# Moving the gated down-projection bias products, and their accumulation into the totals, from inside the first expert unit to after it

A Trainium2 kernel in raw Bass, reviewed for correctness before it was run.

## The reference

~~~python
import math
import jax, jax.numpy as jnp
from jax import lax
import numpy as np
D_MODEL = 1024
BATCH = 1
SEQ = 256
DEPTH = 1
DEC_BATCH = 8
DEC_SEQ = 8
PAST_LEN = 2048
PAGE_SIZE = 128
D_MIX = D_MODEL
CONV_W = D_MIX // 2
CONV_GROUPS = 8
CONV_K = 3
LRU_W = D_MIX - CONV_W
LRU_HEADS = 8
LRU_HEAD_DIM = LRU_W // LRU_HEADS
LRU_CONV_K = 4
LRU_C = 8.0
N_EXPERTS = 32
TOP_K = 4
D_FF = D_MODEL
SWIGLU_LIMIT = 7.0
SWIGLU_ALPHA = 1.702
MOE_BLOCK = 128
LN_EPS = 1e-5
RMS_EPS = 1e-6
DEEPNORM_ALPHA = (2.0 * DEPTH) ** 0.25
DEEPNORM_BETA = (8.0 * DEPTH) ** -0.25
IN_COLS = 3 * CONV_W + 2 * LRU_W
kernel_name = "hybrid_conv_rglru_moe_decoder_step"
def _layer_norm(x, g, b):
    xf = x.astype(jnp.float32)
    mu = jnp.mean(xf, axis=-1, keepdims=True)
    var = jnp.mean(jnp.square(xf - mu), axis=-1, keepdims=True)
    y = (xf - mu) * lax.rsqrt(var + LN_EPS) * g.astype(jnp.float32) + b.astype(jnp.float32)
    return y.astype(x.dtype)
def _rms_norm(x, g):
    xf = x.astype(jnp.float32)
    y = xf * lax.rsqrt(jnp.mean(jnp.square(xf), axis=-1, keepdims=True) + RMS_EPS) * g.astype(jnp.float32)
    return y.astype(x.dtype)
def _causal_dwconv(u, buf, w):
    k = w.shape[0]
    s = u.shape[1]
    full = jnp.concatenate([buf.astype(u.dtype), u], axis=1)
    y = full[:, 0:s] * w[0]
    for j in range(1, k):
        y = y + full[:, j:j + s] * w[j]
    return y, full[:, -(k - 1):]
def _lin_comb(left, right):
    a1, b1 = left
    a2, b2 = right
    return a1 * a2, a2 * b1 + b2
def _rg_lru(xr, h0, wa, ba, wi, bi, lam):
    bsz, s, _ = xr.shape
    xh = xr.reshape(bsz, s, LRU_HEADS, LRU_HEAD_DIM)
    r = jax.nn.sigmoid(jnp.einsum('bshi,hij->bshj', xh, wa).reshape(bsz, s, LRU_W) + ba)
    i = jax.nn.sigmoid(jnp.einsum('bshi,hij->bshj', xh, wi).reshape(bsz, s, LRU_W) + bi)
    log_a = (-LRU_C * r.astype(jnp.float32)) * jax.nn.softplus(-lam.astype(jnp.float32))
    a = jnp.exp(log_a)
    mult = jnp.sqrt(-jnp.expm1(2.0 * log_a))
    bvals = (xr * i).astype(jnp.float32) * mult
    a_cum, b_cum = lax.associative_scan(_lin_comb, (a, bvals), axis=1)
    h = a_cum * h0.astype(jnp.float32)[:, None, :] + b_cum
    return h.astype(xr.dtype), h[:, -1].astype(xr.dtype)
def _mixer(x, buf_a, buf_b, h0, w_in, conv_a_w, conv_b_w, conv_b_b,
           lru_wa, lru_ba, lru_wi, lru_bi, lru_lambda, gn_a, gn_b, w_out):
    u = x @ w_in
    xa, gate_b, gate_c, xl, gl = jnp.split(u, [CONV_W, 2 * CONV_W, 3 * CONV_W, 3 * CONV_W + LRU_W], axis=-1)
    ya, new_a = _causal_dwconv(gate_c * xa, buf_a, conv_a_w)
    ya = gate_b * ya
    xc, new_b = _causal_dwconv(xl, buf_b, conv_b_w)
    xc = xc + conv_b_b
    h, h_last = _rg_lru(xc, h0, lru_wa, lru_ba, lru_wi, lru_bi, lru_lambda)
    yb = h * jax.nn.gelu(gl)
    mix = jnp.concatenate([_rms_norm(ya, gn_a), _rms_norm(yb, gn_b)], axis=-1) @ w_out
    return mix, new_a, new_b, h_last
def _moe(x, router_w, router_b, wg, bg, wu, bu, wd, bd):
    shp = x.shape
    xt = x.reshape(-1, D_MODEL)
    t = xt.shape[0]
    logits = (xt @ router_w + router_b).astype(jnp.float32)
    top_v, top_i = lax.top_k(logits, TOP_K)
    gate = jax.nn.softmax(top_v, axis=-1)
    n_assign = t * TOP_K
    flat_e = top_i.reshape(-1)
    flat_tok = jnp.repeat(jnp.arange(t, dtype=jnp.int32), TOP_K)
    flat_w = gate.reshape(-1)
    order = jnp.argsort(flat_e)
    sorted_e = flat_e[order]
    counts = jnp.bincount(flat_e, length=N_EXPERTS)
    padded = (counts + MOE_BLOCK - 1) // MOE_BLOCK * MOE_BLOCK
    start = jnp.cumsum(counts) - counts
    pend = jnp.cumsum(padded)
    pstart = pend - padded
    rank = jnp.arange(n_assign, dtype=jnp.int32) - start[sorted_e]
    dest = pstart[sorted_e] + rank
    n_blocks = -(-n_assign // MOE_BLOCK) + N_EXPERTS
    p = n_blocks * MOE_BLOCK
    tok_buf = jnp.full((p,), t, dtype=jnp.int32).at[dest].set(flat_tok[order])
    w_buf = jnp.zeros((p,), jnp.float32).at[dest].set(flat_w[order])
    block_start = jnp.arange(n_blocks, dtype=jnp.int32) * MOE_BLOCK
    block_expert = jnp.minimum(jnp.searchsorted(pend, block_start, side='right'), N_EXPERTS - 1)
    x_pad = jnp.concatenate([xt, jnp.zeros((1, D_MODEL), xt.dtype)], axis=0)
    xb = x_pad[tok_buf].reshape(n_blocks, MOE_BLOCK, D_MODEL)
    def expert_block(args):
        xblk, e = args
        g = xblk @ wg[e] + bg[e]
        up = xblk @ wu[e] + bu[e]
        g = jnp.minimum(g, SWIGLU_LIMIT)
        up = jnp.clip(up, -SWIGLU_LIMIT, SWIGLU_LIMIT)
        glu = g * jax.nn.sigmoid(SWIGLU_ALPHA * g)
        return ((up + 1.0) * glu) @ wd[e] + bd[e]
    yb = lax.map(expert_block, (xb, block_expert))
    out = jnp.zeros((t + 1, D_MODEL), jnp.float32).at[tok_buf].add(
        yb.reshape(p, D_MODEL).astype(jnp.float32) * w_buf[:, None])
    return out[:t].astype(x.dtype).reshape(shp)
def _layer(x, buf_a, buf_b, h0, w_in, conv_a_w, conv_b_w, conv_b_b, lru_wa, lru_ba, lru_wi, lru_bi,
           lru_lambda, gn_a, gn_b, w_out, ln1_g, ln1_b, router_w, router_b,
           exp_w_gate, exp_b_gate, exp_w_up, exp_b_up, exp_w_down, exp_b_down, ln2_g, ln2_b):
    mix, new_a, new_b, h_last = _mixer(x, buf_a, buf_b, h0, w_in, conv_a_w, conv_b_w, conv_b_b,
                                       lru_wa, lru_ba, lru_wi, lru_bi, lru_lambda, gn_a, gn_b, w_out)
    x = _layer_norm(DEEPNORM_ALPHA * x + mix, ln1_g, ln1_b)
    ff = _moe(x, router_w, router_b, exp_w_gate, exp_b_gate, exp_w_up, exp_b_up, exp_w_down, exp_b_down)
    x = _layer_norm(DEEPNORM_ALPHA * x + ff, ln2_g, ln2_b)
    return x, new_a, new_b, h_last
def setup_inputs(seed: int = 0) -> dict:
    key = jax.random.key(seed)
    ks = jax.random.split(key, 32)
    f32 = jnp.float32
    nrm = lambda k, shp, sc: jax.random.normal(k, shp, f32) * sc
    a0 = jax.random.uniform(ks[12], (DEPTH, LRU_W), f32, 0.9, 0.999)
    return {
        "x_prompt": nrm(ks[0], (BATCH, SEQ, D_MODEL), 1.0),
        "x_sample": nrm(ks[1], (DEC_BATCH, DEC_SEQ, D_MODEL), 1.0),
        "state_conv_a": nrm(ks[2], (DEPTH, DEC_BATCH, CONV_K - 1, CONV_W), 1.0),
        "state_conv_b": nrm(ks[3], (DEPTH, DEC_BATCH, LRU_CONV_K - 1, LRU_W), 1.0),
        "state_lru_h": nrm(ks[4], (DEPTH, DEC_BATCH, LRU_W), 0.5),
        "w_in": nrm(ks[5], (DEPTH, D_MODEL, IN_COLS), D_MODEL ** -0.5),
        "conv_a_w": nrm(ks[6], (DEPTH, CONV_K, CONV_W), CONV_K ** -0.5),
        "conv_b_w": nrm(ks[7], (DEPTH, LRU_CONV_K, LRU_W), LRU_CONV_K ** -0.5),
        "conv_b_b": nrm(ks[8], (DEPTH, LRU_W), 0.02),
        "lru_wa": nrm(ks[9], (DEPTH, LRU_HEADS, LRU_HEAD_DIM, LRU_HEAD_DIM), LRU_HEAD_DIM ** -0.5),
        "lru_ba": nrm(ks[10], (DEPTH, LRU_W), 0.1),
        "lru_wi": nrm(ks[11], (DEPTH, LRU_HEADS, LRU_HEAD_DIM, LRU_HEAD_DIM), LRU_HEAD_DIM ** -0.5),
        "lru_bi": nrm(ks[13], (DEPTH, LRU_W), 0.1),
        "lru_lambda": jnp.log(a0) - jnp.log1p(-a0),
        "gn_a": 1.0 + nrm(ks[14], (DEPTH, CONV_W), 0.02),
        "gn_b": 1.0 + nrm(ks[15], (DEPTH, LRU_W), 0.02),
        "w_out": nrm(ks[16], (DEPTH, D_MIX, D_MODEL), DEEPNORM_BETA * D_MIX ** -0.5),
        "ln1_g": 1.0 + nrm(ks[17], (DEPTH, D_MODEL), 0.02),
        "ln1_b": nrm(ks[18], (DEPTH, D_MODEL), 0.02),
        "router_w": nrm(ks[19], (DEPTH, D_MODEL, N_EXPERTS), D_MODEL ** -0.5),
        "router_b": nrm(ks[20], (DEPTH, N_EXPERTS), 0.01),
        "exp_w_gate": nrm(ks[21], (DEPTH, N_EXPERTS, D_MODEL, D_FF), D_MODEL ** -0.5),
        "exp_b_gate": nrm(ks[22], (DEPTH, N_EXPERTS, D_FF), 0.02),
        "exp_w_up": nrm(ks[23], (DEPTH, N_EXPERTS, D_MODEL, D_FF), D_MODEL ** -0.5),
        "exp_b_up": nrm(ks[24], (DEPTH, N_EXPERTS, D_FF), 0.02),
        "exp_w_down": nrm(ks[25], (DEPTH, N_EXPERTS, D_FF, D_MODEL), DEEPNORM_BETA * D_FF ** -0.5),
        "exp_b_down": nrm(ks[26], (DEPTH, N_EXPERTS, D_MODEL), 0.02),
        "ln2_g": 1.0 + nrm(ks[27], (DEPTH, D_MODEL), 0.02),
        "ln2_b": nrm(ks[28], (DEPTH, D_MODEL), 0.02),
    }
def reference(x_prompt, x_sample, state_conv_a, state_conv_b, state_lru_h,
              w_in, conv_a_w, conv_b_w, conv_b_b, lru_wa, lru_ba, lru_wi, lru_bi, lru_lambda,
              gn_a, gn_b, w_out, ln1_g, ln1_b, router_w, router_b,
              exp_w_gate, exp_b_gate, exp_w_up, exp_b_up, exp_w_down, exp_b_down, ln2_g, ln2_b):
    xp = x_prompt
    xs = x_sample
    pa, pb, ph, sa, sb, sh = [], [], [], [], [], []
    for l in range(DEPTH):
        w = (w_in[l], conv_a_w[l], conv_b_w[l], conv_b_b[l], lru_wa[l], lru_ba[l], lru_wi[l], lru_bi[l],
             lru_lambda[l], gn_a[l], gn_b[l], w_out[l], ln1_g[l], ln1_b[l], router_w[l], router_b[l],
             exp_w_gate[l], exp_b_gate[l], exp_w_up[l], exp_b_up[l], exp_w_down[l], exp_b_down[l],
             ln2_g[l], ln2_b[l])
        zb_a = jnp.zeros((xp.shape[0], CONV_K - 1, CONV_W), xp.dtype)
        zb_b = jnp.zeros((xp.shape[0], LRU_CONV_K - 1, LRU_W), xp.dtype)
        zh = jnp.zeros((xp.shape[0], LRU_W), xp.dtype)
        xp, na, nb, nh = _layer(xp, zb_a, zb_b, zh, *w)
        pa.append(na); pb.append(nb); ph.append(nh)
        xs, na, nb, nh = _layer(xs, state_conv_a[l], state_conv_b[l], state_lru_h[l], *w)
        sa.append(na); sb.append(nb); sh.append(nh)
    prompt_conv_a = jnp.stack(pa)
    prompt_conv_b = jnp.stack(pb)
    prompt_lru_h = jnp.stack(ph)
    sample_conv_a = jnp.stack(sa)
    sample_conv_b = jnp.stack(sb)
    sample_lru_h = jnp.stack(sh)
    return (xp, xs, prompt_conv_a, prompt_conv_b, prompt_lru_h, sample_conv_a, sample_conv_b, sample_lru_h)
_drawn_inputs = setup_inputs
def setup_inputs(seed=0):
    import zlib
    import numpy as np
    out = dict(_drawn_inputs(seed))
    spreads = {}
    factors = {'gn_a': 3.496,
     'gn_b': 3.107,
     'exp_b_gate': 8.0,
     'exp_b_up': 8.0,
     'exp_b_down': 6.406,
     'ln2_g': 9.642,
     'ln2_b': 8.505,
     'router_b': 3.718}
    for name, (base, spread) in spreads.items():
        noise = np.random.default_rng([zlib.crc32(name.encode()), seed]).standard_normal(out[name].shape)
        drawn = base * np.exp(spread * noise) if base else spread * noise
        out[name] = __import__('jax').numpy.asarray(drawn.astype(out[name].dtype))
    for name, factor in factors.items():
        out[name] = (out[name] * factor).astype(out[name].dtype)
    return out
~~~

## The kernel before

This version passed the check below.

Parts that the change does not touch are left out, as marked.

~~~python
import math
from contextlib import ExitStack
import concourse.bass as bass
from concourse import mybir
P = 128
D = 1024
CH = D // P
SEQ = 256
NB, DS = 8, 8
T = SEQ + NB * DS
TILES = [(0, 128), (128, 128), (256, 64)]
CW = 512
CT = CW // P
HIST = 3
SEG = HIST + DS
S0 = HIST + SEQ
FW = S0 + NB * SEG
OW = FW - HIST
NE, TOPK = 32, 4
UT = 64
MAXU = NE + T * TOPK // UT
TABW = MAXU + 2
HALF = D // 2
SLOTW = 4 * D
NSLOT = 6
ALPHA = 2.0 ** 0.25
LIMIT, SWISH = 7.0, 1.702
LN_EPS, RMS_EPS = 1e-5, 1e-6
LRU_C = 8.0
GELU_A, GELU_B = 0.044715, math.sqrt(2.0 / math.pi)
ROW_WA, ROW_WB, ROW_CB, ROW_BA, ROW_BI, ROW_LAM, ROW_GA, ROW_GB = 0, 3, 7, 8, 9, 10, 11, 12
ROW_SA, ROW_SB, ROW_H0, ROWS = 13, 29, 53, 61
OUT_PA, OUT_PB, OUT_PH, OUT_SA, OUT_SB, OUT_SH, OUTS = 0, 2, 5, 6, 22, 46, 54
IN_GROUPS = [(3, 3), (4, 4), (2, 5), (0, 3), (1, 4)]
LRU_BANKS = [(4, 5), (6, 1), (0, 0)]
CONV_BANKS = [(2, 3), (4, 5), (0, 0)]
LOGIT_BANKS = [1, 7, 3]
SUM_BANKS = [(5, 6), (7, 4), (2, 2)]
SUM_ORDER = (0, 1, 2)
PRIOR = [0, 0, 0, 3, 2, 2]
FIRST_BANKS = (4, 5, 6, 7)
NORM_ORDER = (0, 2, 1)
def hybrid_layer(nc, a):
    fp32, bf16 = mybir.dt.float32, mybir.dt.bfloat16
    i32, u32 = mybir.dt.int32, mybir.dt.uint32
    ALU, ACT, AX = mybir.AluOpType, mybir.ActivationFunctionType, mybir.AxisListType
    with ExitStack() as ctx:
        def sb(name, shape, dt=fp32):
            return ctx.enter_context(nc.sbuf_tensor(name, shape, dt))
        def sem(name):
            return ctx.enter_context(nc.semaphore(name))
# ... lines 52 to 80 left out
        AREA = 15600
# ... lines 82 to 150 left out
        bank = [ctx.enter_context(nc.psum_tensor(f"bank{i}", [P, 512], fp32)) for i in range(8)]
        S = {n: sem(n) for n in (
# ... lines 153 to 163 left out
            "gate_done gate_free up_done up_free sig_done glu_ok hid_ok "
            "member_ok gathered rows_ok xu_psum xu_ok hu_psum hu_ok y_done y_ok "
            "gated_ok spread_psum spread_ok combined total_ok "
            "ln2_centred ln2_var ln2_rstd ln2_norm out_dma dve_step act_step pool_step").split()}
        slot_loaded = [sem(f"slot_loaded{i}") for i in range(NSLOT)]
# ... lines 169 to 256 left out
        def _(pool):
# ... lines 258 to 274 left out
            g.tensor_copy(iota_s[:, :], iota_i[:, 0:UT]).then_inc(S["consts_ok"], 1)
            g.tensor_scalar(unit_steps[:, :], iota_i[:, 1:T // UT], UT, None, ALU.mult).then_inc(S["consts_ok"], 1)
            pool.wait_ge(S["consts_ok"], 5)
            settle(g.iota(iota_i[:, 0:TABW], pattern=[[UT, TABW]], base=1, channel_multiplier=0))
# ... lines 279 to 319 left out
        def _(act):
# ... lines 321 to 458 left out
            with act.Fori(0, n_unit) as u:
# ... lines 460 to 465 left out
                act.wait_ge(S["spread_psum"], u + 1)
                s_.copy(spread, bank[5][:, 0:T]).then_inc(S["spread_ok"], 1)
                act.wait_ge(S["xu_psum"], u + 2)
                s_.copy(xTu, bank[3][:, :]).then_inc(S["xu_ok"], 1)
                act.wait_ge(S["y_done"], u + 1)
                s_.copy(y_rows, bank[2][:, :]).then_inc(S["y_ok"], 1)
            for t, (t0, n) in enumerate(TILES):
                act.wait_ge(S["ln2_var"], t + 1)
# ... lines 474 to 479 left out
        def _(dve):
# ... lines 481 to 510 left out
            dve.wait_ge(S["lam_exp"], 1)
            v.tensor_scalar(w, q, 1.0, None, ALU.add).then_inc(S["lam_w"], 1)
            dve.wait_ge(S["lam_w"], 1)
            settle(v.tensor_scalar(d, w, -1.0, None, ALU.add))
            settle(v.tensor_scalar(rec, d, 1e-30, None, ALU.max))
            settle(v.reciprocal(rec, rec))
            settle(v.tensor_tensor(rec, rec, q, ALU.mult))
            settle(v.tensor_scalar(extra, d, 0.0, None, ALU.is_equal))
            settle(v.tensor_tensor(extra, extra, q, ALU.mult))
            dve.wait_ge(S["lam_ln"], 1)
# ... lines 521 to 523 left out
            settle(v.tensor_tensor(res, res, extra, ALU.add))
            v.tensor_scalar(lam8[:, 0, :], res, -LRU_C, None, ALU.mult)
            v.tensor_scalar(lam8[:, 1, :], res, LRU_C, None, ALU.mult).then_inc(S["lam_ok"], 1)
            dve.wait_ge(S["hist_ok"], CT)
            dve.wait_ge(S["pads_ok"], 1)
# ... lines 529 to 590 left out
            def conv_a_tile(j):
                dve.wait_ge(S["cv_ok"], 2 * (j + 1))
                settle(v.tensor_scalar(conv_a[:, j, :], cv_pad[:, j, 1:1 + OW], chan[:, j, ROW_WA:ROW_WA + 1],
                                       None, ALU.mult))
                for k in range(1, 3):
                    last = v.scalar_tensor_tensor(conv_a[:, j, :], cv_pad[:, j, 1 + k:1 + k + OW],
# ... lines 597 to 640 left out
                add_product(t, [bank[i] for i in LRU_BANKS[t]], 0, "lru_left")
                if t == 0:
                    dve.wait_ge(S["rmsa_psum"], 1)
                    inv_rms_in(3, "rmsa_in")
            dve.wait_ge(S["rmsa_ok"], 1)
            def moments(src, t, n, s):
                v.bn_stats(stats[0:n, t, 0:6], src[0:n, t, 0:512])
                settle(v.bn_stats(stats[0:n, t, 6:12], src[0:n, t, 512:1024]))
                settle(v.bn_aggr(mean_var[0:n, t, :], stats[0:n, t, :].rearrange("p (a b) -> p a b", b=6)))
                settle(v.tensor_scalar(rstd[0:n, t:t + 1], mean_var[0:n, t, 1:2], LN_EPS, None, ALU.add))
                v.reciprocal(rstd[0:n, t:t + 1], rstd[0:n, t:t + 1]).then_inc(S[s], 1)
            def offset(t):
                v.scalar_tensor_tensor(shift[:, t:t + 1], mean_var[:, t, 0:1], -1.0, rstd[:, t:t + 1],
                                       ALU.mult, ALU.mult).then_inc(S["shift_ok"], 1)
            def affine(dst, t, n, centred, count, root, s, order):
                v.scalar_tensor_tensor(dst[0:n, t, :], dst[0:n, t, :], mean_var[0:n, t, 0:1], ln_g[0:n, :],
                                       ALU.subtract, ALU.mult).then_inc(S[centred], 1)
                dve.wait_ge(S[centred], count)
                dve.wait_ge(S[root], order.index(t) + 1)
                v.scalar_tensor_tensor(dst[0:n, t, :], dst[0:n, t, :], rstd[0:n, t:t + 1], ln_b[0:n, :],
                                       ALU.mult, ALU.add).then_inc(s, 1)
            dve.wait_ge(S["ln1_in"], 32)
            def residual(t):
                n, i = TILES[t][1], NORM_ORDER.index(t)
                dve.wait_ge(S["out_psum"], i + 1)
                dve.wait_ge(S["lru_left"], 3)
                add_product(t, [bank[i] for i in CONV_BANKS[t]], 3, "resid_ok")
                dve.wait_ge(S["resid_ok"], i + 1)
                moments(x, t, n, "var_ok")
            def best_experts(t):
                n = P
                dve.wait_ge(S["logit_psum"], NORM_ORDER.index(t) + 1)
                settle(v.tensor_tensor(logits[0:n, t, :], bank[LOGIT_BANKS[t]][0:n, 0:NE], router_b[0:n, :], ALU.add))
                settle(v.max(top_v[0:n, t, :], logits[0:n, t, :]))
                v.tensor_scalar(gsum[0:n, t:t + 1], top_v[0:n, t, 0:1], -1.0, None, ALU.mult).then_inc(S["top_ok"], 1)
                settle(v.max_index(top_i[0:n, t, :].bitcast(u32), top_v[0:n, t, :], logits[0:n, t, :]))
                settle(v.tensor_copy(top_f[0:n, t, :], top_i[0:n, t, 0:TOPK].bitcast(u32)))
                hot = onehot[0:n, t, :].rearrange("p (k e) -> p k e", e=NE)
                settle(v.tensor_tensor(hot, iota_e[0:n, :].unsqueeze(1).to_broadcast([n, TOPK, NE]),
                                       top_f[0:n, t, :].unsqueeze(2).to_broadcast([n, TOPK, NE]), ALU.is_equal))
                settle(v.reduce_sum(chosen_f[0:n, t, :], hot.rearrange("p k e -> p e k"), AX.X))
                v.tensor_copy(chosen[0:n, t, :], chosen_f[0:n, t, :]).then_inc(S["chosen_ok"], 1)
            def normed_gates(t):
                n = P
                dve.wait_ge(S["exp_ok"], NORM_ORDER.index(t) + 1)
                settle(v.reciprocal(gsum[0:n, 3 + t:4 + t], gsum[0:n, 3 + t:4 + t]))
                settle(v.tensor_scalar(gates[0:n, t, :], gates[0:n, t, :], gsum[0:n, 3 + t:4 + t], None, ALU.mult))
            residual(0)
            dve.wait_ge(S["states_ok"], 1)
            settle(v.memset(ends[:, 0:1], 0.0))
            dve.wait_ge(S["rstd_ok"], 1)
            offset(0)
            for i, t in enumerate(NORM_ORDER[1:]):
                residual(t)
                affine(x, t, TILES[t][1], "centred_ok", i + 1, "rstd_ok", x1_ok[t], NORM_ORDER)
            dve.wait_ge(S["router_in"], 32)
            for t in NORM_ORDER:
                best_experts(t)
            def members(dst, where, u):
                for t in range(3):
                    last = v.tensor_scalar(dst[:, t, :], iota_s[:, :], unit_base[:, u], where(t),
                                           ALU.add, ALU.is_equal)
                last.then_inc(S["member_ok"], 1)
            dve.wait_ge(S["rank_psum"], 1)
            rank = bank[6][:, 0:3 * NE].rearrange("p (t e) -> p t e", e=NE)
            settle(v.scalar_tensor_tensor(first_place[:, :], rank[:, :, 0], 1.0, chosen_f[:, :, 0], ALU.add, ALU.mult))
            members(first_member, lambda t: first_place[:, t:t + 1], slice(0, 1))
            counts = bank[6][:, 3 * NE:4 * NE]
            settle(v.tensor_tensor(more, counts.unsqueeze(2).to_broadcast([P, NE, T // UT - 1]),
                                   unit_steps[:, :].unsqueeze(1).to_broadcast([P, NE, T // UT - 1]), ALU.is_gt))
            settle(v.reduce_sum(n_more, more, AX.X))
            settle(v.tensor_tensor_scan(ends[:, 1:NE + 1], n_more, ones[:, 0:NE], 0.0, ALU.add, ALU.add))
            v.tensor_copy(units_through[:, :], ends[0:1, 1:NE + 1])
            v.tensor_scalar(last_unit[:, :], ends[0:1, NE:NE + 1], -1.0, None, ALU.add)
            v.tensor_scalar(ended, ends[:, 1:NE + 1], part_1[:, 0:1], None, ALU.is_lt)
            settle(v.scalar_tensor_tensor(pos, ends[:, 0:NE].unsqueeze(1).to_broadcast([P, 3, NE]), float(UT),
                                          rank, ALU.mult, ALU.add))
            v.reduce_sum(expert_col, ended, AX.X).then_inc(S["expert_col_ok"], 1)
            settle(v.scalar_tensor_tensor(place, pos, 1.0, chosen_f, ALU.add, ALU.mult))
            def gated_members(src, e):
                for t in range(3):
                    last = v.tensor_scalar(gated[:, t, :].rearrange("p (h s) -> p h s", h=2),
                                           src[:, t, :].unsqueeze(1).to_broadcast([P, 2, UT]),
                                           gate_of[:, t, e], None, ALU.mult)
                last.then_inc(S["gated_ok"], 1)
            for t in range(3):
                normed_gates(t)
            picks = picked.rearrange("p t (k e) -> p t k e", e=NE)
            settle(v.tensor_tensor(picks, onehot.rearrange("p t (k e) -> p t k e", e=NE),
                                   gates.unsqueeze(3).to_broadcast([P, 3, TOPK, NE]), ALU.mult))
            settle(v.reduce_sum(gate_of, picks.rearrange("p t k e -> p t e k"), AX.X))
            dve.wait_ge(S["member_ok"], 1)
            gated_members(first_member, slice(0, 1))
            dve.wait_ge(S["expert_psum"], 1)
            v.tensor_scalar(unit_expert[:, :], bank[7][0:1, 0:TABW], float(NE - 1), None, ALU.min)\
                .then_inc(S["tab_ok"], 1)
            dve.wait_ge(S["tab_ok"], 1)
            dve.wait_ge(S["scaled_ok"], 3)
            dve.sem_inc(S["gate_free"], 1)
            dve.wait_ge(S["gathered"], 1)
            v.memset(x_parts[UT:P, 7, :], 0.0).then_inc(S["low_zero"], 1)
            for t in range(2):
                dve.wait_ge(S["hi_ok"], t + 1)
                settle(v.tensor_tensor(x[:, t, :], x[:, t, :], x_parts[:, 3 * t, :], ALU.subtract))
                settle(v.tensor_copy(x_parts[:, 3 * t + 1, :], x[:, t, :]))
                v.tensor_tensor(x_parts[:, 3 * t + 2, :], x[:, t, :], x_parts[:, 3 * t + 1, :], ALU.subtract)\
                    .then_inc(S["parts_ok"], 1)
            dve.wait_ge(S["hi_ok"], 3)
            settle(v.tensor_tensor(x[0:UT, 2, :], x[0:UT, 2, :], x_parts[0:UT, 6, :], ALU.subtract))
            settle(v.tensor_copy(x_parts[0:UT, 7, :], x[0:UT, 2, :]))
            settle(v.tensor_copy(x_parts[UT:P, 6, :], x_parts[0:UT, 7, :]))
            v.tensor_tensor(x_parts[0:UT, 7, :], x[0:UT, 2, :], x_parts[0:UT, 7, :], ALU.subtract)\
                .then_inc(S["parts_ok"], 1)
            n_last = dve.value_load(last_unit[0:1, 0:1], min_val=NE - 1, max_val=MAXU - 1)
            def add_results(u, order, then=None):
                for i, t in enumerate(order):
                    n = TILES[t][1]
                    dve.wait_ge(S["combined"], u * 3 + (i + 1))
                    for h_ in range(2):
                        b = bank[SUM_BANKS[t][h_]]
                        src = b[0:n, :] if t < 2 else b[UT * h_:UT * h_ + UT, :]
                        cols = slice(h_ * HALF, (h_ + 1) * HALF)
                        last = v.tensor_tensor(total[0:n, t, cols], src, total[0:n, t, cols], ALU.add)
                    last.then_inc(S["total_ok"], 1)
                    if then:
                        dve.wait_ge(S["total_ok"], u * 3 + (i + 1))
                        then(t)
            def unit(u, next_expert, next_unit):
                dve.wait_ge(S["gate_done"], u + 1)
                v.tensor_scalar(g_min, bank[0][:, :], LIMIT, None, ALU.min).then_inc(S["gate_free"], 1)
                dve.wait_ge(S["gated_ok"], u + 1)
                members(member, lambda t: place[:, t, next_expert], next_unit)
                dve.wait_ge(S["sig_done"], u + 1)
                v.tensor_tensor(g_min, g_min, sig, ALU.mult).then_inc(S["glu_ok"], 1)
                dve.wait_ge(S["up_done"], u + 1)
                v.tensor_scalar(up_clip, bank[1][:, :], LIMIT, -LIMIT, ALU.min, ALU.max).then_inc(S["up_free"], 1)
                dve.wait_ge(S["up_free"], u + 1)
                dve.wait_ge(S["glu_ok"], u + 1)
                v.scalar_tensor_tensor(hid, up_clip, 1.0, g_min, ALU.add, ALU.mult).then_inc(S["hid_ok"], 1)
                dve.wait_ge(S["gu_bias_used"], u + 1)
                v.tensor_copy(bias_sel[:, :], four_ident[0:3 * NE, next_expert].to_broadcast([3 * NE, UT]))\
                    .then_inc(S["sel_ok"], 1)
                dve.wait_ge(S["spread_psum"], u + 1)
                dve.wait_ge(S["member_ok"], u + 2)
                gated_members(member, next_expert)
            add_results(0, SUM_ORDER)
            second = dve.value_load(unit_expert[0:1, 1:2], min_val=0, max_val=NE - 1)
            unit(0, bass.ds(second, 1), slice(1, 2))
            with dve.Fori(0, n_last) as before:
                e = dve.value_load(unit_expert[0:1, bass.ds(before + 2, 1)], min_val=0, max_val=NE - 1)
                add_results(before + 1, SUM_ORDER)
                unit(before + 1, bass.ds(e, 1), bass.ds(before + 2, 1))
            dve.wait_ge(S["ln2_in"], 32)
            def second_norm(t):
                moments(total, t, TILES[t][1], "ln2_var")
                if t == 0:
                    dve.wait_ge(S["ln2_rstd"], 1)
                    offset(0)
                else:
                    affine(total, t, TILES[t][1], "ln2_centred", t, "ln2_rstd", ln2_ok[t], (0, 1, 2))
            add_results(n_last + 1, (0, 1, 2), then=second_norm)
        @block.tensor
        def _(pe):
            mm = nc.tensor.matmul
            pe.wait_ge(S["ident_ok"], 1)
            for t, (t0, n) in enumerate(TILES):
                pe.wait_ge(x_in[t], 16)
                for c in range(CH):
                    b, col = 2 * t + c // 4, (c % 4) * n
                    last = nc.tensor.transpose(bank[b][:, col:col + n], x[0:n, t, c * P:(c + 1) * P],
                                               ident[0:n, 0:n])
                last.then_inc(S["xt_psum"], 1)
            pe.wait_ge(S["xt_dve"], 3)
            pe.wait_ge(S["xt_act"], 3)
            def by_channel():
                pe.wait_ge(S["params_in"], 16 * 11)
                for j in range(CT):
                    last = nc.tensor.transpose(bank[3][:, j * 64:j * 64 + ROWS], params[:, j * P:(j + 1) * P],
                                               ident[0:ROWS, 0:ROWS])
                last.then_inc(S["chan_psum"], 1)
            def gate_products(j):
                pe.wait_ge(S["xc_ok"], j + 1)
                if j:
                    pe.wait_ge(S["sig_ok"], j)
                mm(bank[4][:, 0:OW], wa_bd[:, j, :], xc[:, j, :], start=True, stop=True)
                mm(bank[5][:, 0:OW], wi_bd[:, j, :], xc[:, j, :], start=True, stop=True)\
                    .then_inc(S["gates_psum"], 1)
            def sum_squares(col, ok, s):
                pe.wait_ge(S[ok], 1)
                for t, (t0, n) in enumerate(TILES):
                    last = mm(bank[7][0:n, col + t:col + t + 1], sq_sum[:, col // 3, t0:t0 + n], ones[:, 0:1],
                              start=True, stop=True)
                last.then_inc(S[s], 1)
            seen = [0] * NSLOT
            first_slot = IN_GROUPS[0][1]
            seen[first_slot] = 1
            w = ring[:, first_slot, :].rearrange("p (c n) -> p c n", n=CW)
            for c in range(CH):
                pe.wait_ge(first_rows[c] if c < CH - 1 else slot_loaded[first_slot], 16)
                for j in range(CT):
                    last = mm(bank[FIRST_BANKS[j]][:, 0:T], w[:, c, j * P:(j + 1) * P], xT[:, c, :],
                              start=c == 0, stop=c == CH - 1)
                    if c == CH - 1:
                        last.then_inc(S["proj_done"], 1)
                if c == 3:
                    by_channel()
            freed = {2: ("gl_ok", 1), 3: ("c_ok", 1), 4: ("cv_ok", 2)}
            for gi, (g, s) in enumerate(IN_GROUPS):
                if gi == 0:
                    continue
                seen[s] += 1
                w = ring[:, s, :].rearrange("p (c n) -> p c n", n=CW)
                for j in range(CT):
                    if j == 0:
                        pe.wait_ge(slot_loaded[s], 16 * seen[s])
                    if gi == 1 and j == 3:
                        pe.wait_ge(S["chan_ok"], 1)
                    if gi > 1:
                        name, per = freed[gi]
                        pe.wait_ge(S[name], per * (j + 1))
                    for c in range(CH):
                        last = mm(bank[j][:, 0:T], w[:, c, j * P:(j + 1) * P], xT[:, c, :],
                                  start=c == 0, stop=c == CH - 1)
                    last.then_inc(S["proj_done"], 1)
                    if gi == 2:
                        if j == 0:
                            pe.wait_ge(S["gatew_in"], 64)
                        gate_products(j)
                    if gi == 4 and j == 1:
                        pe.wait_ge(S["consts_ok"], 6)
                        sum_squares(0, "sqb_ok", "rmsb_psum")
            def out_product(t, banks, grp, s):
                t0, n = TILES[t]
                sides = [(h_, c) for h_ in range(2) for c in range(CT)] if t < 2 else \
                    [(h_, c) for c in range(CT) for h_ in range(2)]
                for h_, c in sides:
                    out = bank[banks[h_]][0:n, :] if t < 2 else bank[banks[h_]][UT * h_:UT * h_ + UT, :]
                    last = mm(out, mixT[:, grp * CT + c, t0:t0 + n], slot(s)[:, c, h_ * 512:(h_ + 1) * 512],
                              start=c == 0, stop=c == CT - 1, skip_group_check=t == 2)
                return last
            pe.wait_ge(S["yb_ok"], 1)
            pe.wait_ge(slot_loaded[5], 32)
            pe.wait_ge(S["sig_ok"], CT)
            for t in range(3):
                if t:
                    pe.wait_ge(S["bank_dve"], CT)
                    pe.wait_ge(S["plain_ok"], CT)
                if t == 1:
                    sum_squares(3, "sqa_ok", "rmsa_psum")
                out_product(t, LRU_BANKS[t], 1, 5).then_inc(S["lru_psum"], 1)
            pe.wait_ge(slot_loaded[3], 48)
            for i, t in enumerate(NORM_ORDER):
                if i:
                    pe.wait_ge(S["lru_left"], 3)
                out_product(t, CONV_BANKS[t], 0, 3).then_inc(S["out_psum"], 1)
            def states_rows():
                pe.wait_ge(S["states_ok"], 1)
                for j in range(CT):
                    last = nc.tensor.transpose(bank[6][0:OUTS, j * P:(j + 1) * P], states[:, j, 0:OUTS],
                                               ident[:, :])
                last.then_inc(S["states_psum"], 1)
            pe.wait_ge(S["router_in"], 32)
            pe.wait_ge(S["four_ok"], 1)
            def x1t(t):
                t0, n = TILES[t]
                pe.wait_ge(x1_ok[t], 1)
                for c in range(CH):
                    b, col = ((2, 4)[t] + c // 4, (c % 4) * P) if t < 2 else (0, c * n)
                    last = nc.tensor.transpose(bank[b][:, col:col + n], x[0:n, t, c * P:(c + 1) * P],
                                               ident[0:n, 0:n])
                last.then_inc(S["x1t_psum"], 1)
            def router(t):
                t0, n = TILES[t]
                pe.wait_ge(S["x1t_act"], NORM_ORDER.index(t) + 1)
                for c in range(CH):
                    j = c % 4
                    last = mm(bank[LOGIT_BANKS[t]][j * NE:(j + 1) * NE, 0:n], router_w[:, c, :], xT[:, c, t0:t0 + n],
                              start=c < 4, stop=c >= 4, tile_position=(0, j * NE), skip_group_check=True)
                last.then_inc(S["part_psum"], 1)
            def logit_sum(t):
                pe.wait_ge(S["part_ok"], NORM_ORDER.index(t) + 1)
                mm(bank[LOGIT_BANKS[t]][:, 0:NE], logit_part[:, t, :], four_ident[:, :], start=True, stop=True)\
                    .then_inc(S["logit_psum"], 1)
            first, second, third = NORM_ORDER
            x1t(first)
            router(first)
            x1t(second)
            logit_sum(first)
            router(second)
            logit_sum(second)
            states_rows()
            x1t(third)
            router(third)
            logit_sum(third)
            pe.wait_ge(S["states_sb"], 1)
            pe.wait_ge(S["chosen_ok"], 3)
            for t, (t0, n) in enumerate(TILES):
                for t2 in range(t):
                    mm(bank[6][:, t * NE:(t + 1) * NE], ones_bf[:, :], chosen[:, t2, :],
                       start=t2 == 0, stop=False)
                before_it = earlier_bf[:, :] if t < 2 else earlier_twice[:, :, :].rearrange("p a n -> p (a n)")
                mm(bank[6][:, t * NE:(t + 1) * NE], before_it, chosen[0:n, t, :],
                   start=t == 0, stop=True)
            for t, (t0, n) in enumerate(TILES):
                last = mm(bank[6][:, 3 * NE:4 * NE], ones_bf[0:n, :], chosen[0:n, t, :],
                          start=t == 0, stop=t == 2)
            last.then_inc(S["rank_psum"], 1)
            def gather():
                for k in range(8):
                    for side in range(2):
                        last = mm(bank[3][side * UT:(side + 1) * UT, :], member[:, k // 3, :],
                                  x_parts[:, k, side * HALF:(side + 1) * HALF], start=k == 0, stop=k == 7,
                                  skip_group_check=True)
                last.then_inc(S["gathered"], 1)
            def first_gather():
                for t, (t0, n) in enumerate(TILES):
                    for side in range(2):
                        last = mm(bank[3][side * UT:(side + 1) * UT, :], first_member[0:n, t, :],
                                  x[0:n, t, side * HALF:(side + 1) * HALF], start=t == 0, stop=t == 2,
                                  skip_group_check=True)
                last.then_inc(S["gathered"], 1)
            def transposed(b, src, s):
                for c in range(4):
                    last = nc.tensor.transpose(bank[b][:, c * P:(c + 1) * P],
                                               src.rearrange("p (k c) -> p c k", c=4)[:, c, :], ident[:, :])
                last.then_inc(S[s], 1)
            pe.wait_ge(S["member_ok"], 1)
            first_gather()
            pe.wait_ge(S["expert_col_ok"], 1)
            mm(bank[7][0:1, 0:TABW], expert_col[0:TABW, :], ident[0:TABW, 0:TABW], start=True, stop=True)\
                .then_inc(S["expert_psum"], 1)
            pe.wait_ge(S["rows_ok"], 1)
            transposed(3, x_rows, "xu_psum")
            pe.wait_ge(S["gated_ok"], 1)
            for t, (t0, n) in enumerate(TILES):
                last = nc.tensor.transpose(bank[5][0:NE, t0:t0 + n], gate_of[0:n, t, :], ident[0:n, 0:n])
            last.then_inc(S["gates_T_psum"], 1)
            pe.wait_ge(S["tab_ok"], 1)
            n_last = pe.value_load(last_unit[0:1, 0:1], min_val=NE - 1, max_val=MAXU - 1)
            def product(b, m, left, s, e, between=None):
                for hf in range(2):
                    pe.wait_ge(slot_loaded[2 * m + hf], e * 16 + 16 * (PRIOR[2 * m + hf] + 1))
                    w = slot(2 * m + hf)
                    for c in range(4):
                        lhsT = left[:, c * P + hf * UT:c * P + hf * UT + UT]
                        end = hf == 1 and c == 3
                        for side in range(2):
                            last = mm(bank[b][side * UT:(side + 1) * UT, :], lhsT,
                                      w[:, c, side * HALF:(side + 1) * HALF],
                                      start=m == 2 and hf == 0 and c == 0, stop=end, skip_group_check=True)
                    if hf == 0:
                        last.then_inc(half_used[m], 1)
                        if between:
                            between()
                last.then_inc(S[s], 1)
            def biased(b, m):
                for side in range(2):
                    last = mm(bank[b][side * UT:(side + 1) * UT, :], bias_sel[:, :],
                              bias_parts[:, m, side * HALF:(side + 1) * HALF], start=True, stop=False, skip_group_check=True)
                return last
            def gated_biases():
                pe.wait_ge(S["down_bias_in"], 16)
                pe.wait_ge(S["gates_T_ok"], 1)
                for t in SUM_ORDER:
                    t0, n = TILES[t]
                    for h_ in range(2):
                        b = bank[SUM_BANKS[t][h_]]
                        last = mm(b[0:n, :] if t < 2 else b[UT * h_:UT * h_ + UT, :], gates_T[:, t0:t0 + n],
                                  down_bias[:, 2 * h_:2 * h_ + 2, :], start=True, stop=True, skip_group_check=True)
                    last.then_inc(S["combined"], 1)
            def combine(u, order):
                pe.wait_ge(S["spread_ok"], u + 1)
                pe.wait_ge(S["y_ok"], u + 1)
                for t in order:
                    t0, n = TILES[t]
                    for h_ in range(2):
                        b = bank[SUM_BANKS[t][h_]]
                        last = mm(b[0:n, :] if t < 2 else b[UT * h_:UT * h_ + UT, :],
                                  spread[UT * h_:UT * h_ + UT, t0:t0 + n], y_rows[UT * h_:UT * h_ + UT, :],
                                  start=True, stop=True, skip_group_check=True)
                    last.then_inc(S["combined"], 1)
            def unit(u, e, results):
                pe.wait_ge(S["xu_ok"], u + 1)
                pe.wait_ge(S["sel_ok"], u + 1)
                pe.wait_ge(S["gate_free"], u + 1)
                biased(0, 0)
                product(0, 0, xTu, "gate_done", e, between=results)
                biased(1, 1).then_inc(S["gu_bias_used"], 1)
                product(1, 1, xTu, "up_done", e)
                pe.wait_ge(S["parts_ok"], 3)
                pe.wait_ge(S["low_zero"], 1)
                pe.wait_ge(S["member_ok"], u + 2)
                gather()
                pe.wait_ge(S["total_ok"], u * 3 + 3)
                pe.wait_ge(S["gated_ok"], u + 1)
                for t, (t0, n) in enumerate(TILES):
                    last = nc.tensor.transpose(bank[5][:, t0:t0 + n], gated[0:n, t, :], ident[0:n, 0:n])
                last.then_inc(S["spread_psum"], 1)
                pe.wait_ge(S["hid_ok"], u + 1)
                transposed(4, hid, "hu_psum")
                pe.wait_ge(S["rows_ok"], u + 2)
                transposed(3, x_rows, "xu_psum")
                pe.wait_ge(S["hu_ok"], u + 1)
                product(2, 2, hTu, "y_done", e)
            pe.wait_ge(S["bias_split"], 1)
            unit(0, 0, gated_biases)
            with pe.Fori(0, n_last) as before:
                e = pe.value_load(unit_expert[0:1, bass.ds(before + 1, 1)], min_val=0, max_val=NE - 1)
                unit(before + 1, e, lambda: combine(before, SUM_ORDER))
            combine(n_last, (0, 1, 2))
_INS = ["x_prompt", "x_sample", "state_conv_a", "state_conv_b", "state_lru_h", "w_in", "conv_a_w", "conv_b_w",
        "conv_b_b", "lru_wa", "lru_ba", "lru_wi", "lru_bi", "lru_lambda", "gn_a", "gn_b", "w_out", "ln1_g", "ln1_b",
        "router_w", "router_b", "exp_w_gate", "exp_b_gate", "exp_w_up", "exp_b_up", "exp_w_down", "exp_b_down",
        "ln2_g", "ln2_b"]
_OUTS = [("y_prompt", (1, SEQ, D)), ("y_sample", (NB, DS, D)), ("prompt_conv_a", (1, 1, 2, CW)),
         ("prompt_conv_b", (1, 1, 3, CW)), ("prompt_lru_h", (1, 1, CW)), ("sample_conv_a", (1, NB, 2, CW)),
         ("sample_conv_b", (1, NB, 3, CW)), ("sample_lru_h", (1, NB, CW))]
def kernel(**inputs):
    import numpy as np
    import concourse.bacc as bacc
    from concourse.bass_utils import run_bass_kernel_spmd
    nc = bacc.Bacc("TRN2", target_bir_lowering=False, num_devices=1)
    arrays, args = {}, {}
    for name in _INS:
        v = np.ascontiguousarray(inputs[name])
        arrays[f"in_{name}"] = v
        args[name] = nc.dram_tensor(f"in_{name}", v.shape, mybir.dt.from_np(v.dtype), kind="ExternalInput").ap()
    for name, shape in _OUTS:
        args[name] = nc.dram_tensor(f"out_{name}", shape, mybir.dt.float32, kind="ExternalOutput").ap()
    hybrid_layer(nc, args)
    r = run_bass_kernel_spmd(nc, [arrays], core_ids=[0])
    return tuple(r.results[0][f"out_{name}"] for name, _ in _OUTS)
~~~

## The change

The gated down-projection biases are a one-time contribution to the totals. They used to run between the two halves of unit 0's gate product, where they needed the bias DMA and the transposed gates early. The change issues them once unit 0 is complete, and the vector engine adds them just before its loop, so the first unit reaches its expert products sooner. Waits on the spread copy and the `y_rows` copy protect the PSUM banks that the bias products now share with unit 0, and the unit's wait on earlier results is skipped when there are none.

~~~diff
--- before.py
+++ after.py
@@ -782,11 +782,11 @@
                     .then_inc(S["sel_ok"], 1)
                 dve.wait_ge(S["spread_psum"], u + 1)
                 dve.wait_ge(S["member_ok"], u + 2)
                 gated_members(member, next_expert)
-            add_results(0, SUM_ORDER)
             second = dve.value_load(unit_expert[0:1, 1:2], min_val=0, max_val=NE - 1)
             unit(0, bass.ds(second, 1), slice(1, 2))
+            add_results(0, SUM_ORDER)
             with dve.Fori(0, n_last) as before:
                 e = dve.value_load(unit_expert[0:1, bass.ds(before + 2, 1)], min_val=0, max_val=NE - 1)
                 add_results(before + 1, SUM_ORDER)
                 unit(before + 1, bass.ds(e, 1), bass.ds(before + 2, 1))
@@ -1000,10 +1000,13 @@
                 return last
             def gated_biases():
                 pe.wait_ge(S["down_bias_in"], 16)
                 pe.wait_ge(S["gates_T_ok"], 1)
+                pe.wait_ge(S["spread_ok"], 1)
                 for t in SUM_ORDER:
                     t0, n = TILES[t]
+                    if t == 2:
+                        pe.wait_ge(S["y_ok"], 1)
                     for h_ in range(2):
                         b = bank[SUM_BANKS[t][h_]]
                         last = mm(b[0:n, :] if t < 2 else b[UT * h_:UT * h_ + UT, :], gates_T[:, t0:t0 + n],
                                   down_bias[:, 2 * h_:2 * h_ + 2, :], start=True, stop=True, skip_group_check=True)
@@ -1030,9 +1033,10 @@
                 pe.wait_ge(S["parts_ok"], 3)
                 pe.wait_ge(S["low_zero"], 1)
                 pe.wait_ge(S["member_ok"], u + 2)
                 gather()
-                pe.wait_ge(S["total_ok"], u * 3 + 3)
+                if results:
+                    pe.wait_ge(S["total_ok"], u * 3 + 3)
                 pe.wait_ge(S["gated_ok"], u + 1)
                 for t, (t0, n) in enumerate(TILES):
                     last = nc.tensor.transpose(bank[5][:, t0:t0 + n], gated[0:n, t, :], ident[0:n, 0:n])
                 last.then_inc(S["spread_psum"], 1)
@@ -1042,9 +1046,10 @@
                 transposed(3, x_rows, "xu_psum")
                 pe.wait_ge(S["hu_ok"], u + 1)
                 product(2, 2, hTu, "y_done", e)
             pe.wait_ge(S["bias_split"], 1)
-            unit(0, 0, gated_biases)
+            unit(0, 0, None)
+            gated_biases()
             with pe.Fori(0, n_last) as before:
                 e = pe.value_load(unit_expert[0:1, bass.ds(before + 1, 1)], min_val=0, max_val=NE - 1)
                 unit(before + 1, e, lambda: combine(before, SUM_ORDER))
             combine(n_last, (0, 1, 2))
~~~

## The check

The check is the build for the chip, then a run in the instruction-level simulator with its race detector on. The run must end, and the outputs must be finite and agree with the reference within bounds. The ways it can end:

A. it passes
B. a data race: two accesses to the same memory (SBUF, PSUM or DRAM) that nothing orders, a PSUM bank conflict among them
C. a semaphore race: a wait that different increments can meet, or an increment or clear that is not ordered with a wait and can change what the wait sees
D. deadlock or hang: instructions wait on each other for ever, whether the build finds the cycle, the simulator stops, or the run times out
E. NaN or inf turns up in an output or on the way
F. wrong values: finite, but they differ from the reference by more than the check allows
G. a read of memory that was never written or still holds another tile's data, or an access out of bounds
H. the build refuses the kernel: no space, an operand or instruction that the hardware rules do not allow, or a check of the builder such as low-precision accumulation
I. the chip stops the program with an error

## The review, before the run

**PSUM reuse, unit 0 into `gated_biases`.** `SUM_BANKS` is (5,6), (7,4), (2,2).
- Bank 5 holds unit 0's spread transposes. ACT copies them out, and `pe.wait_ge(S["spread_ok"], 1)` covers that.
- Bank 4 holds transposed `hid`. PE passes `hu_ok` 1 before the down product, so it is free.
- Bank 2 holds `y`. `pe.wait_ge(S["y_ok"], 1)` stands before t == 2.
- Bank 6 (ranks) and bank 7 (expert table) are read by DVE before its `tab_ok` increment, which PE waits for.

These are safe.

**PSUM reuse, `gated_biases` into `combine(0)`.** This is the place that deserves the least trust. `gated_biases` raises `combined` to 3, and DVE's `add_results(0)` then reads banks 5, 6, 7, 4 and 2 and raises `total_ok` to 3. The next PE writer of those banks is `combine(0)`, called between the halves of unit 1's gate product on loop trip `before` = 0.

`combine(0)` waits only for `spread_ok` >= 1 and `y_ok` >= 1. Both were already met inside `gated_biases`.

The old ordering came from `pe.wait_ge(S["total_ok"], u * 3 + 3)` in unit 0, which is now under `if results:` and skipped. In unit 1 the same line waits for 6, but it stands after `gather()`, hence after `combine(0)` has written.

The other PE waits between `gated_biases` and `combine(0)` are:
- `xu_ok` >= 2 comes from ACT's copy during unit 0.
- `sel_ok` >= 2 comes from the `bias_sel` copy in DVE's `unit(0)`, before `add_results(0)` in DVE order.
- `gate_free` >= 2: the initial `sem_inc` gives 1, and the first instruction of DVE's `unit(0)` gives 2, again before `add_results(0)`.
- `slot_loaded[0]` is raised by a weight DMA, whose release follows PE's use of the slots.

None follows the bias additions. The matmul into `bank[5]` and DVE's `tensor_tensor` from `bank[5]` are therefore unordered, and likewise for 6, 7, 4 and 2. The Trainium skill's PSUM page says the hardware does not arbitrate a TensorE write against a VectorE access in one bank and quadrant. Six DVE adds of 512 columns may finish while PE is in its eight half-product matmuls, so the values may be right. Timing is not an order, though, and a race detector should report it. From trip 1 on, the `total_ok` wait of the preceding unit closes the gap.

**A second weak place in bank 5.** The `gate_of` transposes into `bank[5][0:NE, ...]` are copied out under `gates_T_ok`. That wait used to precede unit 0's spread transposes, because it sat in `gated_biases`. Now it comes after them. Only an indirect chain, perhaps through `hi_ok` and `parts_ok`, could order the copy before the transposes, and the producing lines are not shown.

**Counts.** `combined` gets 3 from the biases, 3 per loop trip and 3 at the end. `add_results(0)`, `add_results(before + 1)` and `add_results(n_last + 1)` match this. `total_ok` >= 6 in unit 1 needs `combined` up to 6, which `combine(0)` supplies.

**Deadlock.** DVE's `unit(0)` needs `gate_done`, `sig_done`, `up_done` and `spread_psum`, none of which now needs the biases. `gated_biases` needs ACT's copies of unit 0 and of the transposed gates, and the bias DMA. No cycle.

**SBUF.** `spread` and `y_rows` for unit 1 are rewritten after `combine(0)` in PE order. `gated` is rewritten only after `spread_psum`. These three are safe.

**Numerics and shapes.** The biases are still added first to the scaled `total`, since `scaled_ok` 3 was passed earlier. Operands and `start=True` flags are unchanged.

Chances: A 9%, B 84%, C 1%, D 2%, E 1%, F 2%, G 0.5%, H 0.3%, I 0.2%.

Forecast: B

## The result

The version failed with a data race.

~~~text
PsumBankConflict: PSUM bank conflict (core 0): PE WRITE(bank5) and the earlier Activation READ(bank5) both use PSUM bank 5, partitions 0-31, and nothing orders them: the earlier instruction is Activation instruction #97 and engine PE is only synchronized with Activation instructions through #96. Two engines may not access one 2048-byte PSUM bank within the same 32-partition quadrant at the same time, reads included and whether or not their bytes overlap (here partitions 0-31 on Activation and 0-127 on PE): the bank is one single-ported RAM per partition and the hardware does not arbitrate. On trn2 the NEFF runs to completion and NRT reports TRAINIUM_NC_ERROR_TYPE_PSUM_COLLISION (NRT_EXEC_COMPLETED_WITH_ERR, code 1004), a colliding read can return corrupted data and a colliding Activation or DVE write is mostly dropped; measured for every pairing of a PE write, an Activation read or write and a DVE read or write in one block, clean across quadrants and across banks. Order the two with a semaphore wait, or put them on different banks. (neuron-cc's scheduler fences such pairs, in a pass concourse does not run; Tile serializes the accesses to each PSUM bank.)
Prior Instruction I-398 : ACT TensorCopy wait:S[gates_T_psum]>=1 out=[dt.float32@mixT_set+1600:[[2560, 32], [1, 320]]] in=[dt.float32@bank5_set:[[512, 32], [1, 320]]]  update:S[gates_T_ok]++1
Current Instruction I-1551 :  PE Matmult wait:S[gated_ok]>=1 out=[dt.float32@bank5_set:[[512, 128], [1, 128]]] in=[dt.float32@ident_set:[[128, 128], [1, 128]], dt.float32@area_set+4783:[[15600, 128], [1, 128]]] start_tensor_calc=True stop_tensor_calc=True is_transpose=True tile_size=(128, 128) tile_position=(0, 0) 
~~~

## The repair

A later version passed the same check. Against the failing version:

~~~diff
--- before.py
+++ after.py
@@ -1008,18 +1008,19 @@
                         pe.wait_ge(S["y_ok"], 1)
                     for h_ in range(2):
                         b = bank[SUM_BANKS[t][h_]]
                         last = mm(b[0:n, :] if t < 2 else b[UT * h_:UT * h_ + UT, :], gates_T[:, t0:t0 + n],
                                   down_bias[:, 2 * h_:2 * h_ + 2, :], start=True, stop=True, skip_group_check=True)
                     last.then_inc(S["combined"], 1)
             def combine(u, order):
                 pe.wait_ge(S["spread_ok"], u + 1)
                 pe.wait_ge(S["y_ok"], u + 1)
+                pe.wait_ge(S["total_ok"], u * 3 + 3)
                 for t in order:
                     t0, n = TILES[t]
                     for h_ in range(2):
                         b = bank[SUM_BANKS[t][h_]]
                         last = mm(b[0:n, :] if t < 2 else b[UT * h_:UT * h_ + UT, :],
                                   spread[UT * h_:UT * h_ + UT, t0:t0 + n], y_rows[UT * h_:UT * h_ + UT, :],
                                   start=True, stop=True, skip_group_check=True)
                     last.then_inc(S["combined"], 1)
             def unit(u, e, results):
@@ -1030,18 +1031,20 @@
                 product(0, 0, xTu, "gate_done", e, between=results)
                 biased(1, 1).then_inc(S["gu_bias_used"], 1)
                 product(1, 1, xTu, "up_done", e)
                 pe.wait_ge(S["parts_ok"], 3)
                 pe.wait_ge(S["low_zero"], 1)
                 pe.wait_ge(S["member_ok"], u + 2)
                 gather()
                 if results:
                     pe.wait_ge(S["total_ok"], u * 3 + 3)
+                else:
+                    pe.wait_ge(S["gates_T_ok"], 1)
                 pe.wait_ge(S["gated_ok"], u + 1)
                 for t, (t0, n) in enumerate(TILES):
                     last = nc.tensor.transpose(bank[5][:, t0:t0 + n], gated[0:n, t, :], ident[0:n, 0:n])
                 last.then_inc(S["spread_psum"], 1)
                 pe.wait_ge(S["hid_ok"], u + 1)
                 transposed(4, hid, "hu_psum")
                 pe.wait_ge(S["rows_ok"], u + 2)
                 transposed(3, x_rows, "xu_psum")
                 pe.wait_ge(S["hu_ok"], u + 1)
~~~

## Which parts matter

Each of these was run through the same check:

- only the part of the repair at lines 1017 to 1017 (from `for t in order:`) of the failing version: failed with a data race, as before
- only the part of the repair at lines 1039 to 1039 (from `pe.wait_ge(S["gated_ok"], u + 1)`) of the failing version: failed with a data race ("PsumBankConflict: PSUM bank conflict (core 0): PE WRITE(bank5) and the earlier DVE READ(bank5) both use PSUM bank 5, partitions 0-31, and nothing orders them: the earlier instruction is DVE instruction #223 and engine PE is only synchronized with DVE instructions through #219. Two engines may not access one 2048-byte PSUM bank within the same 32-partition quadrant at the same time, reads included and whether or not their bytes overlap (here partitions 0-127 on DVE and 0-127 on PE): the bank is one single-ported RAM per partition and the hardware does not")

## Why

The change removed two orderings on PSUM bank 5, and the runs of parts show that both were needed.

**The race reported.** Before unit 0, PE transposes `gate_of` into `bank[5][0:NE, t0:t0 + n]` and raises `gates_T_psum`. ACT copies that region to SBUF and raises `gates_T_ok`. This is the message's prior instruction: it reads 32 partitions by 320 columns of `bank5_set` and updates `S[gates_T_ok]`.

PE's only wait on `gates_T_ok` is in `gated_biases`. That function used to run as `between` inside unit 0's gate product, ahead of the spread transposes into bank 5. The change calls it after `unit(0, 0, None)`, so the wait now comes after those transposes.

The message's current instruction is the first of them. It is a transpose with 128 by 128 output into bank 5 under `S[gated_ok]>=1`, which is `gated_ok` at `u + 1` for u = 0. Just before it, PE waits for `parts_ok`, `low_zero`, `member_ok` and `gated_ok`. In the code shown, DVE raises all four without a direct wait for the ACT copy. The producers of `hi_ok`, which `parts_ok` depends on, and of `scaled_ok`, which DVE waits for before it raises `low_zero`, `parts_ok` and the second `member_ok`, are left out, as are those of some waits that PE makes earlier. The tool settles that point: PE is synchronised with ACT through #96, and the copy is #97.

**The second race.** Unit 0's `total_ok` >= 3 wait now stands under `if results:` and is skipped. On the first loop trip, `combine(0)` writes `SUM_BANKS`, and its own waits are `spread_ok` >= 1 and `y_ok` >= 1, both already met in `gated_biases`. DVE's `add_results(0)` may still be reading those banks. Unit 1's `total_ok` >= 6 wait comes after `combine(0)`.

The run with only the wait at 1039 reported this kind of pair: DVE read of bank 5, instruction #223, with PE synchronised through #219. The numbers fit if waits are not counted. #219 would be the `bias_sel` copy behind `sel_ok`, #220 to #222 the three multiplies of `gated_members`, and #223 the first add of `add_results(0)`. The message is cut before it names the instructions, so this is an inference.

**The repair.** The branch `else: pe.wait_ge(S["gates_T_ok"], 1)` puts the ACT copy before unit 0's transposes. The line `pe.wait_ge(S["total_ok"], u * 3 + 3)` in `combine` puts the bias additions before `combine(0)`. For u >= 1 unit u has already made the same wait, so the new line matters only at u = 0. Both lines make PE wait for the actual reader, so they cure the races and do not merely silence the check.

Neither line suffices alone. With only the `combine` wait the run failed as before. With only the `gates_T_ok` wait the second race appeared. The first failing run had stopped at the earlier race and so said nothing of the later one. No line of the repair is idle.

The evidence does not show whether the accesses would overlap in time. It names bank 5 only; by the code, the second race also covers banks 6, 7, 4 and 2 (not run separately).

## On a chip

Harm is possible if the accesses overlap. The Trainium skill's PSUM page measured that a TensorE write meeting a ScalarE or VectorE read in one bank and quadrant ends with status 1004 and mostly wrong data for the reader, which here would damage `gates_T` or the totals. Whether ACT and DVE would in fact always finish first on a chip is not shown.

## The review in hindsight

The letter was right, and both races were seen. The deciding step was to follow `pe.wait_ge(S["total_ok"], u * 3 + 3)` under `if results:` and list every PE wait between `gated_biases` and `combine(0)`, showing that none follows the bias additions. The run with only the `gates_T_ok` wait bears that out.

The race that fired first was the one ranked second: "Only an indirect chain, perhaps through `hi_ok` and `parts_ok`, could order the copy before the transposes". Leaving that open was fair, because the producer of `hi_ok` is left out. The visible waits allowed a somewhat firmer statement, though. `gated_ok` reaches 1 before PE even issues the transposes that the ACT copy reads, and DVE raises `low_zero` and the second `member_ok` without a direct wait for that copy, the latter before it waits for `sig_done`. What remained open were chains through left-out producers, such as those of `hi_ok` and `scaled_ok`. This race also comes earlier in PE's order than `combine(0)`.

## What to carry to other kernels

When a block moves later in an engine's stream, list each wait inside it and ask which instructions between the old and new places relied on that wait; here a `gates_T_ok` wait inside the moved block also guarded a bank rewrite outside it. When a wait is made conditional, find the next writer of each buffer it guarded and check that the last access by each other engine is waited for before that write. A race report names the first conflict met, so after a repair check the remaining reuses of the same bank again.
